# A change to a kernel

A Trainium2 kernel in raw Bass. Each change is traced through the code before it is run; then its result is given, and at the end why.

## The inputs

From the reference program:

~~~python
D_MODEL = 1024
BATCH = 1
SEQ = 512
DEPTH = 1
CONV_CH = D_MODEL
CONV_WIDTH = 31
HEAD_DIM = 64
N_Q_HEADS = 16
N_KV_HEADS = 2
GROUP = N_Q_HEADS // N_KV_HEADS
ATTN_W = N_Q_HEADS * HEAD_DIM
KV_W = N_KV_HEADS * HEAD_DIM
WINDOW = 128
BLOCK = 128
ROPE_THETA = 10000.0
PEER_HEADS = 8
N_KEYS = 128
N_EXPERTS = N_KEYS * N_KEYS
PEER_DKEY = 256
PEER_DHALF = PEER_DKEY // 2
PEER_TOPK = 16
PEER_CHUNK = 128
IN_COLS = 2 * CONV_CH + ATTN_W + 2 * KV_W + 2 * D_MODEL
EPS = 1e-6
NEG = -1e30
PLE_DIM = 256
D_FF = 2816
GLA_HEADS = 4
GLA_DK = 128
GLA_DV = 256
GLA_LOWRANK = 16
GLA_TAU = 16.0
GLA_CHUNK = 64
DSA_HEADS = 8
DSA_LATENT = 128
IDX_HEADS = 8
IDX_DIM = 64
TOPK_MAX = 256
Q_BLOCK = 128
REL_BUCKETS = 32
REL_MAX_DIST = 128
D_IN = sum(IN_SIZES)
_drawn_inputs = setup_inputs
def setup_inputs(seed=0):
    out = dict(first_inputs(seed))
    for name, value in second_inputs(seed + 1).items():
        if name != "x":
            out[name + "_2"] = value
    return out
def setup_inputs(seed=0):
    import zlib
    import numpy as np
    out = dict(_drawn_inputs(seed))
    spreads = {}
    factors = {'norm1_g': 4.358,
     'b_in': 5.183,
     'conv_b': 5.337,
     'conv_ln_g': 4.688,
     'conv_ln_b': 8.0,
     'attn_sinks': 8.0,
     'norm2_g': 5.932,
     'gla_alpha_b_2': 4.569,
     'gla_out_norm_2': 3.973,
     'ckv_norm_2': 6.699,
     'ffn2_norm_2': 3.331,
     'ple_norm_2': 6.674}
    for name, (base, spread) in spreads.items():
        noise = np.random.default_rng([zlib.crc32(name.encode()), seed]).standard_normal(out[name].shape)
        drawn = base * np.exp(spread * noise) if base else spread * noise
        out[name] = __import__('jax').numpy.asarray(drawn.astype(out[name].dtype))
    for name, factor in factors.items():
        out[name] = (out[name] * factor).astype(out[name].dtype)
    return out
~~~

## The kernel

This version passes the check below. Parts that the changes do not touch are left out, as marked.

~~~python
from contextlib import ExitStack
import numpy as np
import concourse.bass as bass
from concourse import mybir
F32 = mybir.dt.float32
BF16 = mybir.dt.bfloat16
F32R = mybir.dt.float32r
I32 = mybir.dt.int32
U32 = mybir.dt.uint32
ALU = mybir.AluOpType
ACT = mybir.ActivationFunctionType
AX = mybir.AxisListType
P = 128
S = 512
D = 1024
KT = D // P
NB = S // P
# ... lines 18 to 24 stand in the diff
DH = 8
SEL = 128
EPS = 1e-6
# ... lines 28 to 39 stand in the diff
    ("f2_in", 44), ("f2_out", 22), ("ple_proj", 2), ("ple_gate", 8),
]
START = {}
SLOTS = 0
for _name, _k in STREAM:
    START[_name] = SLOTS
    SLOTS += _k
COLS = [
    ("norm1", 8), ("b_glu", 16), ("b_q", 8), ("b_k", 2), ("b_gates", 16), ("conv_w", 8 * TAPS),
    ("conv_b", 8), ("ln_g", 8), ("ln_b", 8), ("norm2", 8), ("final1", 8), ("ffn1_n", 8),
# ... lines 50 to 58 left out
SQ = {"ident": 0, "mean": 128, "rot": 256, "iota": 384}
MAXD = 639
class Signal:
    def __init__(self, nc, ctx, name):
        self.sem = ctx.enter_context(nc.semaphore(name))
        self.n = 0
        self.first = 1
    def by_dma(self):
        self.first = 0
        return self
    def plan(self, k):
        base = self.n
        self.n += k
        return base
    def wait(self, e, value):
        e.wait_ge(self.sem, value + self.first)
def build(nc, a, out, stop=99, start=0):
    ctx = ExitStack()
    queues = {"pe": [], "act": [], "dve": [], "pool": [], "sp": []}
    def on(engine):
        def put(f):
            queues[engine].append(f)
            return f
        return put
    def sb(c, name, shape, dt=F32):
        return c.enter_context(nc.sbuf_tensor(name, shape, dt))
    def two_names(c, plain, rounded, shape):
        with ExitStack() as first:
            one = sb(first, plain, shape)
        return one, sb(c, rounded, shape, F32R)
# ... lines 89 to 91 left out
    def sig(name):
        if name not in signals:
            signals[name] = Signal(nc, ctx, "s_" + name)
        return signals[name]
    def tile(T, t):
        if isinstance(t, int):
            return T[:, t, :]
        return T[:, bass.ds(t, 1), :].rearrange("p a s -> p (a s)")
    def col(T, c):
        return T[:, c:c + 1] if isinstance(c, int) else T[:, bass.ds(c, 1)]
    def view(ap, *dims):
        return bass.AP(tensor=ap.tensor, offset=ap.offset, ap=[ap.ap[0], *[list(d) for d in dims]])
    X = sb(ctx, "x_res", [P, KT, S])
    H, Hh = two_names(ctx, "h_norm", "h_norm_hi", [P, KT, S])
    ring = sb(ctx, "ring", [P, RING, D])
# ... lines 107 to 110 left out
    PS = ctx.enter_context(nc.psum_tensor("ps", [P, 8, 512], F32))
# ... lines 112 to 114 left out
    iota = sq[:, SQ["iota"]:SQ["iota"] + P]
# ... lines 116 to 119 left out
    arrive = [ctx.enter_context(nc.semaphore(f"s_slot{r}")) for r in range(RING)]
    slot_done = sig("slot_done")
# ... lines 122 to 125 left out
    on("act")(lambda e: e.sem_inc(evac_act.sem, 4))
    on("dve")(lambda e: e.sem_inc(evac_dve.sem, 4))
# ... lines 128 to 130 left out
    on("dve")(lambda e: e.sem_inc(glu_done.sem, 2))
    glu_done.n = 2
    slot_done.n = 0
    @on("sp")
    def _(e):
        e.dma_start(cst[:, :], a["cols"]).then_inc(s_const.sem, 16)
        e.dma_start(X[:, :, :], a["xT"].rearrange("(k p) s -> p k s", p=P)).then_inc(s_const.sem, 16)
        e.dma_start(sq[:, :], a["squares"]).then_inc(s_const.sem, 16)
        for r in range(RING):
            e.dma_start(ring[:, r, :], a["stream"][r]).then_inc(arrive[r], 16)
        with e.Fori(1, total // RING) as i:
            for r in range(RING):
                slot_done.wait(e, (i - 1) * RING + r + 1)
                e.dma_start(ring[:, r, :], a["stream"][i * RING + r]).then_inc(arrive[r], 16)
        for n in range(total // RING * RING, total):
            slot_done.wait(e, n - RING + 1)
            e.dma_start(ring[:, n % RING, :], a["stream"][n]).then_inc(arrive[n % RING], 16)
    CONST_IN = 48
    s_held = sig("held")
    def held(e):
        e.sem_inc(s_held.sem, 1)
# ... lines 152 to 158 left out
            def f(e):
                e.drain().then_inc(phase.sem, 1)
                phase.wait(e, want)
            on(name)(f)
    def use_slot(e, n0, i, per, r):
        n = n0 + r
        e.wait_ge(arrive[n % RING], i * (16 * per // RING) + 16 * (n // RING + 1))
        return ring[:, n % RING, :]
    def tiles_of(slot):
        return slot.rearrange("p (k c) -> p k c", k=KT)
    s_hi, s_lo = sig("slot_hi"), sig("slot_lo")
    class Split:
        def __init__(self, m, name, first, count, buffers=RING):
            self.parts = sb(m, name, [P, buffers, 2, D], F32R)
            self.buffers = buffers
            self.base = s_hi.plan(count) - first
            s_lo.plan(count)
        def hi(self, e, i, per, n):
            b = n % self.buffers
            e.wait_ge(arrive[n % RING], i * (16 * per // RING) + 16 * (n // RING + 1))
            slot_done.wait(e, i * per + (n - self.buffers + 1))
            e.activation(self.parts[:, b, 0, :], ring[:, n % RING, :], ACT.Copy)\
                .then_inc(s_hi.sem, 1)
        def lo(self, e, i, per, n):
            b = n % self.buffers
            s_hi.wait(e, i * per + (n + self.base + 1))
            held(e)
            e.tensor_tensor(self.parts[:, b, 1, :], ring[:, n % RING, :],
                            self.parts[:, b, 0, :].bitcast(F32), ALU.subtract).then_inc(s_lo.sem, 1)
        def use(self, e, i, per, n):
            s_lo.wait(e, i * per + (n + self.base + 1))
            return [tiles_of(self.parts[:, n % self.buffers, v, :]) for v in range(2)]
        def lows(self, first, count):
            @on("pool")
            def _(e):
                self.loop(e, self.lo, first, count)
        def loop(self, e, f, first, count):
            if count >= 8:
                with e.Fori(0, count // 4) as i:
                    for r in range(4):
                        f(e, i, 4, first + r)
                first, count = first + count // 4 * 4, count % 4
# ... lines 201 to 207 stand in the diff
        n0 = START[name]
        fbase = free.n
        others = [(s, s.n) for s in (evac_act, evac_dve, glu_done)]
        def one(e, i, r):
            w = tiles_of(use_slot(e, n0, i, 4, r))
            free.wait(e, i * 4 + (fbase + r - 3))
            for k in range(KT):
                if first_wait and isinstance(i, int) and i == 0 and r == 0:
                    first_wait[0].wait(e, first_wait[1] + k + 1)
                m = e.matmul(PS[:, banks[r], :], w[:, k, :], rhs(k), start=k == 0, stop=k == KT - 1)
            m.then_inc(slot_done.sem, 1)
        @on("pe")
        def _(e):
            for s, v in others:
                s.wait(e, v)
            for r in range(min(4, n)):
                one(e, 0, r)
            if n >= 8:
                with e.Fori(1, n // 4) as i:
                    for r in range(4):
                        one(e, i, r)
        return n0
    def evacuate(engine, name, n, op, done, before=None, banks=(0, 1, 2, 3)):
        n0 = START[name]
        done.plan(n)
        @on(engine)
        def _(e):
            if before:
                before(e)
            def one(i, r):
                slot_done.wait(e, i * 4 + (n0 + r + 1))
# ... lines 239 to 249 left out
    def rms_norm(gain, dst=H, bank=7, ready=None, split=None):
        b_sq, b_mm, b_root, b_h, b_inv = (s_sq.plan(KT), s_sqmm.plan(KT), s_root.plan(1),
# ... lines 252 to 255 left out
        def _(e):
            for k in range(KT):
# ... lines 258 to 263 left out
                e.activation(norm_sq[:, k % 2, :], X[:, k, :], ACT.Square).then_inc(s_sq.sem, 1)
            s_sqmm.wait(e, b_mm + KT)
            if b_h:
                s_h.wait(e, b_h)
            e.activation(norm_r[:, :], PS[:, bank, :], ACT.Sqrt, bias=c_("eps")).then_inc(s_root.sem, 1)
            if split:
                for k in range(KT):
                    s_np.wait(e, b_np + k + 1)
                    e.activation(Hh[:, k, :], split[1][:, k % 4, :], ACT.Copy).then_inc(s_nh.sem, 1)
        @on("pe")
        def _(e):
            for k in range(KT):
                s_sq.wait(e, b_sq + k + 1)
                e.matmul(PS[:, bank, :], mean, norm_sq[:, k % 2, :], start=k == 0,
                         stop=k == KT - 1).then_inc(s_sqmm.sem, 1)
        @on("dve")
        def _(e):
# ... lines 281 to 283 left out
            if split:
                low, t = split
                for k in range(KT + 1):
# ... lines 287 to 290 left out
                    if k:
                        s_nh.wait(e, b_nh + k)
                        e.tensor_tensor(low[:, k - 1, :], t[:, (k - 1) % 4, :],
                                        Hh[:, k - 1, :].bitcast(F32), ALU.subtract).then_inc(s_h.sem, 1)
# ... lines 295 to 299 left out
    def finish(last=None):
# ... lines 301 to 313 left out
        seeded = [x.sem for x in signals.values() if x.first]
        queues["pool"].insert(0, lambda e: [e.sem_inc(x, 1) for x in seeded + [go]])
# ... lines 316 to 325 left out
    def glu(name, pairs, tmp, act, func, value, first_wait, split=None, low=None):
        n0 = START[name]
# ... lines 328 to 336 left out
        def _(e):
            for s, v in others:
                s.wait(e, v)
            def one(e, i, r):
                for j in range(2):
# ... lines 342 to 353 left out
                    m.then_inc(slot_done.sem, 1)
# ... lines 355 to 367 left out
        def _(e):
            def one(e, i, r):
                slot_done.wait(e, i * 4 + (n0 + 2 * r + 2))
                glu_gate.wait(e, i * 2 + (b_gate + r + 1))
                value(e, i * 2 + r, PS[:, 2 * r + 1, :], tmp[:, r, :]).then_inc(glu_done.sem, 1)
            loop(e, one)
# ... lines 374 to 378 left out
    def mixer1():
# ... lines 380 to 390 left out
        Sb = sb(m, "scores", [P, 2, NB, 2 * P])
# ... lines 392 to 395 left out
        bv = sb(m, "b_v", [P, P])
# ... lines 397 to 400 left out
        def _(e):
            e.dma_start(rb[:, :].bitcast(I32), a["positions"].partition_broadcast(P)).then_inc(s_in.sem, 16)
            e.dma_start(M[:, :, :], a["band_mask"]).then_inc(s_in.sem, 16)
            e.dma_start(sinks[:, :], a["sinks"].partition_broadcast(P)).then_inc(s_in.sem, 16)
            e.dma_start(bv[:, :], a["b_v"].partition_broadcast(P)).then_inc(s_in.sem, 16)
            s_const.wait(e, CONST_IN)
        s_zero = sig("m1_zero")
        @on("pool")
        def _(e):
            e.memset(U[:, :, 0:TAPS - 1], 0.0)
            e.memset(kz[:, :, :], 0.0)
            e.memset(V[:, 0, :], 0.0).then_inc(s_zero.sem, 1)
        on("pe")(lambda e: s_const.wait(e, CONST_IN))
        on("dve")(lambda e: s_const.wait(e, CONST_IN))
        b_h = rms_norm("norm1")
# ... lines 416 to 441 left out
        def _(e):
            for n, dst in enumerate((sin, cos)):
                s_ang.wait(e, n + 1)
                e.activation(dst[:, :], dst[:, :], ACT.Sin).then_inc(s_trig.sem, 1)
# ... lines 446 to 482 left out
        def _(e):
            for j in range(2):
                slot_done.wait(e, n_kv + j + 1)
                e.activation(O[:, j, :], PS[:, j, :], ACT.Identity, bias=c_("b_k", j))\
                    .then_inc(evac_act.sem, 1)
        @on("pool")
        def _(e):
            s_trig.wait(e, 2)
            for j in range(2):
                evac_act.wait(e, e_act + j + 1)
                e.tensor_tensor(qr[:, j, :], O[:, j, :], cos[:, :], ALU.mult).then_inc(s_kc.sem, 1)
# ... lines 494 to 529 left out
        def _(e):
# ... lines 531 to 539 left out
            def one(g, t, it, b):
# ... lines 541 to 553 left out
                for h in range(2):
                    s_ex.wait(e, t * 2 + (h + 1))
                    for c in range(2 * NB):
                        bank = (0 if h else 4) + c // 4
# ... lines 558 to 574 left out
        def _(e):
            s_kz.wait(e, 4)
            def one(g, t, it, b):
                s_qr.wait(e, t)
                e.tensor_tensor(ra[:, :], tile(Q, t), cos[:, :], ALU.mult).then_inc(s_aqc.sem, 1)
            tiles_loop(e, one)
        @on("dve")
        def _(e):
            def one(g, t, it, b):
# ... lines 584 to 588 left out
                e.tensor_tensor(qr[:, b, :], ra[:, :], rb[:, :], ALU.add).then_inc(s_qr.sem, 1)
                for h in range(2):
                    s_sc.wait(e, t * 2 + (h + 1))
                    mx, nm, ds = st[:, h, 0, :], st[:, h, 1, :], st[:, h, 2, :]
# ... lines 593 to 602 left out
                    e.tensor_scalar(ds, nm, col(sinks, t * 2 + h), None, ALU.add).then_inc(s_sm.sem, 1)
# ... lines 604 to 622 left out
        def _(e):
            def gate(t, j):
                slot_done.wait(e, t * 2 + (n_g + j + 1))
                e.activation(tile(G, t * 2 + j), PS[:, 7, :], ACT.Identity, bias=cd("b_gates", t * 2 + j))\
                    .then_inc(evac_act.sem, 1)
            def one(g, t, it, b):
# ... lines 629 to 636 left out
                for h in range(2):
                    s_tr.wait(e, t * 2 + (h + 1))
                    s_pv.wait(e, t * 2)
                    bank = 0 if h else 4
# ... lines 641 to 644 left out
                e.activation(tile(O, t), PS[:, 2, :], ACT.Copy).then_inc(s_oe.sem, 1)
# ... lines 646 to 648 left out
        def _(e):
            e.drain()
            with e.Fori(0, 2 * KT) as i:
                e.activation(tile(G, i), tile(G, i), ACT.Sigmoid).then_inc(s_sg.sem, 1)
# ... lines 653 to 658 left out
        def _(e):
            s_sg.wait(e, 2 * KT)
            with e.Fori(0, KT) as i:
                evac_act.wait(e, i + (ao + 1))
                e.tensor_tensor(tile(H, i), tile(H, i), tile(G, i + KT), ALU.mult).then_inc(s_ao.sem, 1)
# ... lines 664 to 666 left out
        def _(e):
            e.drain().then_inc(s_y.sem, 1)
            s_mu.wait(e, 1)
            for c in range(KT):
                e.tensor_tensor(Y[:, c, :], Y[:, c, :], PS[:, 5, :], ALU.subtract).then_inc(s_xc.sem, 1)
# ... lines 672 to 701 left out
        def merge(e, t, bank):
            e.tensor_tensor(tile(G, t), bank, tile(G, t), ALU.mult)
            e.drain()
            s_ao.wait(e, t + 1)
            return e.tensor_tensor(tile(Q, t), tile(G, t), tile(H, t), ALU.add)
        evacuate("dve", "conv_out", KT, merge, evac_dve)
        pe_gemm("w_out", KT, lambda k: Q[:, k, :], (evac_dve, merged), free=evac_dve)
        evac_add("w_out", KT)
        barrier()
# ... lines 711 to 724 stand in the diff
        raw = sb(sc, "peer_scores", [P, 8, NKEY])
# ... lines 726 to 731 stand in the diff
        idx, idxf = sb(sc, "top_index", [P, 8, TOPK], U32), sb(sc, "top_index_f", [P, 8, TOPK])
        best = sb(sc, "best", [P, NB, TOPK])
        pos = sb(sc, "best_pos", [P, NB, TOPK], U32)
        pa, pb = sb(sc, "pos_row", [P, NB, TOPK], U32), sb(sc, "pos_col", [P, NB, TOPK], U32)
        gsum = sb(sc, "gate_sum", [P, NB * PH])
# ... lines 737 to 786 stand in the diff
                for c in range(n):
                    e.max(vals[:, c, 0:8], values(c))
                e.drain()
                for c in range(n):
                    e.max_index(index[:, c, 0:8], vals[:, c, 0:8], values(c))
                    e.match_replace(left[:, c, :], vals[:, c, 0:8], values(c), TAKEN)
                e.drain()
                for c in range(n):
# ... lines 795 to 833 left out
        def _(e):
# ... lines 835 to 846 left out
            for v in range(3):
                s_tt.wait(e, v + 1)
                e.tensor_copy(TT[:, v, :] if v < 2 else gate_row[:, :], PS[:, v, :]).then_inc(s_tabT.sem, 1)
            e.tensor_copy(iota_b[:, :], iota)
            for v in range(3):
                e.drain()
                e.tensor_copy(gp[:, v, :], gate_row[:, :])
                e.drain()
                if v < 2:
                    e.tensor_tensor(gate_row[:, :], gate_row[:, :], gp[:, v, :], ALU.subtract)
        @on("act")
        def _(e):
            s_gx.wait(e, 1)
            v = T[:, 2, :, :]
            e.activation(v, v, ACT.Exp).then_inc(s_ge.sem, 1)
        @on("pe")
        def _(e):
            s_tab.wait(e, 1)
            s_qe.wait(e, 2 * PH)
            for v in range(3):
                for n in range(NB):
                    mm = e.transpose(PS[:, v, n * P:(n + 1) * P], T[:, v, n, :], ident)
# ... lines 869 to 993 stand in the diff
    def ffn(n):
        m = ExitStack()
        F = [sb(m, f"ffn{n}_hidden_{v}", [P, FT, S], F32R) for v in ("hi", "lo")]
        low = sb(m, f"ffn{n}_x_lo", [P, KT, S], F32R)
        tmp = sb(m, f"ffn{n}_tmp", [P, 4, S])
        n0, nd = START[f"f{n}_in"], START[f"f{n}_out"]
        split = Split(m, f"ffn{n}_slots", n0, 3 * FT)
        split.lows(n0, 3 * FT)
        on("act")(lambda e: [split.hi(e, 0, 4, n0 + r) for r in range(2)])
        b_h = rms_norm(f"ffn{n}_n", split=(low, tmp))
        first = glu_done.n
        def hidden(e, p, bank, t):
            e.tensor_tensor(t, bank, t, ALU.mult)
# ... lines 1007 to 1013 left out
        def _(e):
            def slot(i, r, first_, last):
                glu_done.wait(e, i * 4 + (first + r + 1))
                w = split.use(e, i, 4, nd + r)
                x = [tile(F[v], i * 4 + r) for v in range(2)]
                for d in range(KT):
                    if first_ and d < 4:
                        glu_done.wait(e, first + FT)
                    mm = product3(e, PS[:, d, :], w, d, x, first_, last)
                mm.then_inc(slot_done.sem, 1)
# ... lines 1024 to 1033 left out
        def _(e):
            slot_done.wait(e, nd + FT)
            for d in range(KT):
                e.scalar_tensor_tensor(out=X[:, d, :], in0=PS[:, d, :], scalar=0.5, in1=X[:, d, :],
                                       op0=ALU.mult, op1=ALU.add).then_inc(evac_dve.sem, 1)
# ... lines 1039 to 1041 left out
    def mixer2():
# ... lines 1043 to 1062 left out
        def _(e):
            e.dma_start(alw, a["alpha_w"]).then_inc(s_in.sem, 16)
            e.dma_start(lmask[:, :, :], a["level_mask"]).then_inc(s_in.sem, 16)
            e.dma_start(tri[:, :], a["causal"]).then_inc(s_in.sem, 16)
        b_h = rms_norm("mix_n")
# ... lines 1068 to 1072 left out
        on("dve")(lambda e: e.sem_inc(s_acc.sem, 2))
# ... lines 1074 to 1077 left out
        def _(e):
            s_h.wait(e, b_h + KT)
# ... lines 1080 to 1088 left out
            mm.then_inc(slot_done.sem, 1)
            for j in range(6):
# ... lines 1091 to 1093 left out
                mm.then_inc(slot_done.sem, 1)
# ... lines 1095 to 1113 left out
        def _(e):
            slot_done.wait(e, nh + 1)
            e.activation(gaT, PS[0:16, 0, :], ACT.Copy).then_inc(s_hd.sem, 1)
            e.activation(iw[:, :, :].rearrange("p n h -> p (n h)"), PS[:, 1, 0:32], ACT.Copy,
                         scale=8 ** -0.5).then_inc(s_hd.sem, 1)
            for j, dst in enumerate([ikT] + [iqT[:, t, :] for t in range(4)] + [ckvT[:, :]]):
                slot_done.wait(e, nh + j + 2)
                e.activation(dst, PS[:, 2 + j, :], ACT.Copy).then_inc(s_hd.sem, 1)
# ... lines 1122 to 1193 left out
        def _(e):
            with e.Fori(0, 2) as i:
                for r in range(4):
                    slot_done.wait(e, i * 4 + (n_qk + r + 1))
                    e.activation(tile(qk, i * 4 + r), PS[:, r, :], ACT.Copy,
                                 scale=1.0 if r % 2 else P ** -0.5).then_inc(evac_act.sem, 1)
# ... lines 1200 to 1215 left out
        def _(e):
            for c in range(2):
                slot_done.wait(e, nv + 4 * c + 4)
                for n in range(NB):
                    e.activation(v[:, n, c * 512:(c + 1) * 512], PS[:, 4 * c + n, :], ACT.Copy)\
                        .then_inc(evac_act.sem, 1)
# ... lines 1222 to 1289 left out
        def _(e):
            s_la.wait(e, 1)
            with e.Fori(0, GH) as h:
# ... lines 1293 to 1340 left out
                for n in range(1, NB - 1):
                    e.drain()
                    ins = e.scalar_tensor_tensor(
# ... lines 1344 to 1350 left out
                for n in range(NB):
                    ins = e.tensor_scalar(ot[:, n, :], PS[:, 4 + n // 2, (n % 2) * GDV:(n % 2 + 1) * GDV],
# ... lines 1353 to 1372 left out
        def _(e):
            def gate(h, r):
                slot_done.wait(e, h * 8 + (nw + r + 1))
                e.activation(tile(wide, h * 8 + r), PS[:, 6 + r % 2, :], ACT.Copy)\
                    .then_inc(evac_act.sem, 1)
# ... lines 1378 to 1410 left out
        LO = [0, P, 3 * P, 6 * P, 10 * P]
# ... lines 1412 to 1417 left out
        BS = sb(ds_, "bias_and_selection", [P, 10 * P])
        L = sb(ds_, "dsa_logits", [P, 10 * P])
# ... lines 1420 to 1434 left out
        def _(e):
# ... lines 1436 to 1451 left out
            with e.Fori(0, 2) as i:
                for r in range(4):
                    h = i * 4 + r
                    d_nm.wait(e, h + 1)
                    for n in range(NB):
                        seg = L[:, LO[n]:LO[n + 1]]
                        ins = e.activation(seg, seg, ACT.Exp, bias=dst_[:, 0, n:n + 1],
# ... lines 1459 to 1466 left out
        def _(e):
# ... lines 1468 to 1473 left out
            with e.Fori(0, DH) as h:
# ... lines 1475 to 1479 left out
                for n in range(NB):
                    ins = e.tensor_tensor(BS[:, LO[n]:LO[n + 1]],
# ... lines 1482 to 1486 left out
        def _(e):
# ... lines 1488 to 1493 left out
            with e.Fori(0, 2) as i:
                for r in range(4):
# ... lines 1496 to 1510 left out
                    mm.then_inc(slot_done.sem, 1)
# ... lines 1512 to 1530 left out
        def _(e):
# ... lines 1532 to 1536 left out
            with e.Fori(0, 2) as i:
                for r in range(4):
# ... lines 1539 to 1542 left out
                    for n in range(NB):
                        ins = e.scalar_tensor_tensor(
                            out=L[:, LO[n]:LO[n + 1]], in0=PS[:, LB[n], OFF[n]:OFF[n] + (n + 1) * P],
                            scalar=P ** -0.5, in1=BS[:, LO[n]:LO[n + 1]], op0=ALU.mult, op1=ALU.add)
                    ins.then_inc(d_l.sem, 1)
                    e.drain()
                    for n in range(NB):
                        ins = e.tensor_reduce(dst_[:, 0, n:n + 1], L[:, LO[n]:LO[n + 1]], AX.X,
                                              ALU.max, negate=True)
                    ins.then_inc(d_nm.sem, 1)
# ... lines 1553 to 1556 left out
                    for n in range(NB):
                        seg = L[:, LO[n]:LO[n + 1]]
                        ins = e.tensor_scalar(seg, seg, dst_[:, 2, n:n + 1], None, ALU.mult)
                    ins.then_inc(d_nrm.sem, 1)
                    slot_done.wait(e, i * 4 + (ng + r + 1))
# ... lines 1562 to 1578 left out
    def ple():
# ... lines 1580 to 1588 left out
        def _(e):
            s_pin.wait(e, 16)
            for j in range(2):
# ... lines 1592 to 1598 left out
                mm.then_inc(slot_done.sem, 1)
        @on("act")
        def _(e):
            for t in range(KT):
                slot_done.wait(e, npj + t // 4 + 1)
                e.activation(pp[:, t, :], PS[:, t % 7, :], ACT.Copy).then_inc(s_pp.sem, 1)
        b_h = rms_norm("ple_n")
        on("pe")(lambda e: s_pp.wait(e, KT))
        pe_gemm("ple_gate", KT, lambda k: H[:, k, :], (s_h, b_h))
        g0 = evac_act.n
# ... lines 1609 to 1612 left out
        def _(e):
            e.drain()
            for t in range(KT):
                evac_act.wait(e, g0 + t + 1)
                e.tensor_tensor(gt[:, t, :], gt[:, t, :], pp[:, t, :], ALU.mult)
                e.drain()
                e.tensor_tensor(X[:, t, :], X[:, t, :], gt[:, t, :], ALU.add).then_inc(s_pl.sem, 1)
# ... lines 1620 to 1630 left out
def tiles(w, K=KT):
    n = w.shape[1] // P
    return w.reshape(K, P, n, P).transpose(2, 1, 0, 3).reshape(n, P, K * P)
def columns(v):
    return v.reshape(-1, P).T
def stream_parts(i):
    w_in = i["w_in"][0]
    val, gate, q, k, v, gates = (w_in[:, s:e] for s, e in (
        (0, 1024), (1024, 2048), (2048, 3072), (3072, 3200), (3200, 3328), (3328, 5376)))
    yield "glu", np.stack([tiles(gate), tiles(val)], 1).reshape(16, P, D)
    yield "q", tiles(q)
    yield "kv", tiles(np.concatenate([k[:, :64], k[:, :64], k[:, 64:], k[:, 64:], v], 1))
    yield "gates", tiles(gates)
    yield "attn_o", tiles(i["w_attn_o"][0])
    yield "conv_out", tiles(i["w_conv_out"][0])
# ... lines 1646 to 1652 stand in the diff
            yield f"u{q_}", u[q_ * JQ:(q_ + 1) * JQ]
        yield f"v{q_}", v[q_].reshape(JQ, P, D)
def stream_parts2(i):
    for n in (1, 2):
        w = i[f"ffn{n}_w_in_2"][0]
        yield f"f{n}_in", np.stack([tiles(w[:, :FT * P]), tiles(w[:, FT * P:])], 1).reshape(-1, P, D)
        yield f"f{n}_out", i[f"ffn{n}_w_out_2"][0].reshape(FT, P, D)
    w = i["mix_w_in_2"][0]
    at = np.cumsum([0, 512, 512, 1024, 1024, 16, 1024, 128, 512, 64, 8, 2048])
    gq, gk, gv, gr, ga, dq, dkv, iq, ik, iw, gates = (w[:, s:e] for s, e in zip(at[:-1], at[1:]))
    yield "misc", tiles(np.concatenate([ga, iw, np.zeros((D, P - 24), np.float32)], 1))
    yield "ik", tiles(np.concatenate([ik, ik], 1))
    yield "iq", tiles(iq)
    yield "dkv", tiles(dkv)
    yield "gqk", np.stack([tiles(gq), tiles(gk)], 1).reshape(8, P, D)
# ... lines 1668 to 1674 left out
def level_masks():
    s_, t_ = np.arange(P)[:, None], np.arange(P)[None]
# ... lines 1677 to 1742 left out
~~~

## The check

Each version is built for the chip and then run in the instruction-level simulator with its race detector on. The run must end, and the outputs must be finite and agree with the reference within bounds. A version can fail by a data race, a semaphore race, a deadlock, NaN or inf, wrong values, a read of memory that it has not written, or a refusal by the build. The simulator fills memory that was never written with NaN and refuses most reads of bytes that still belong to an earlier tile.

## Change 1, to the kernel above

~~~diff
--- before.py
+++ after.py
@@ -18,7 +18,7 @@
 TAPS = 31
 HEADS, HD = 16, 64
 PH, NKEY, TOPK = 8, 128, 16
-NQ = 4
+NQ = 8
 JQ = NKEY // NQ
 FT = 2816 // P
 GH, GDV = 4, 256
@@ -28,12 +28,14 @@
 NEG = -1e30
 TAKEN = -3e38
 RING = 4
+THREE = ((0, 0), (0, 1), (1, 0))
 TWO_PI = 6.283185307179586
 MAGIC = 12582912.0
 STREAM = [
     ("glu", 16), ("q", 8), ("kv", 3), ("gates", 16), ("attn_o", 8), ("conv_out", 8), ("w_out", 8),
-    ("peer_q_u0", 48), ("u1", 32), ("v0", 32), ("u2", 32), ("v1", 32), ("u3", 32),
-    ("v2", 32), ("v3", 32),
+    ("peer_q_u0", 32), ("u1", 16),
+    *[(f"{kind}{q_ + 2 * (kind == 'u')}", 16) for q_ in range(6) for kind in "vu"],
+    ("v6", 16), ("v7", 16),
     ("f1_in", 44), ("f1_out", 22),
     ("misc", 1), ("ik", 1), ("iq", 4), ("dkv", 1), ("gqk", 8), ("gv", 8), ("wide2", 32),
     ("gla_out", 8), ("dsa_out", 8), ("mix_out", 8),
@@ -201,7 +203,7 @@
             for r in range(count):
                 f(e, 0, 4, first + r)
     def product3(e, psum, w, k, x, start, stop):
-        for v, (a_, b_) in enumerate(((0, 0), (0, 1), (1, 0))):
+        for v, (a_, b_) in enumerate(THREE):
             mm = e.matmul(psum, w[a_][:, k, :], x[b_], start=start and v == 0, stop=stop and v == 2)
         return mm
     def pe_gemm(name, n, rhs, first_wait=None, free=evac_act, banks=(0, 1, 2, 3)):
@@ -711,14 +713,11 @@
         m.close()
     def peer():
         m = ExitStack()
-        A0 = sb(m, "experts_0", [P, JQ, S])
+        low = sb(m, "peer_x_lo", [P, KT, S], F32R)
+        A, A_lo = two_names(m, "experts", "experts_lo", [P, 2 * JQ, S])
         TT = sb(m, "picks_T", [P, 2, S])
         gate_row = norm_r
-        gp = sb(m, "gate_parts", [P, 3, S], BF16)
-        iota_b = sb(m, "iota_bf16", [P, P], BF16)
-        hot_i = sb(m, "key1_one_hot", [P, 2, 16, P], BF16)
-        hot_e = sb(m, "key2_one_hot", [P, 16, JQ], BF16)
-        hot_j = sb(m, "gate_at_key2", [P, 2, 3, 16, JQ], BF16)
+        split = Split(m, "peer_slots", START["peer_q_u0"], START["f1_in"] - START["peer_q_u0"], 2)
         sc = ExitStack()
         keysT = sb(sc, "sub_keys_T", [P, 2 * PH, NKEY])
         qh = sb(sc, "peer_q", [P, 2, S])
@@ -726,6 +725,8 @@
         work = sb(sc, "scores_left", [P, 8, NKEY])
         cand = sb(sc, "sums", [P, NB, TOPK * TOPK])
         cand2 = sb(sc, "sums_left", [P, NB, TOPK * TOPK])
+        with ExitStack() as only_norm:
+            normed = sb(only_norm, "normed", [P, 4, S])
         eq_a, eq_b = sb(sc, "row_hot", [P, NB * TOPK, TOPK]), sb(sc, "col_hot", [P, NB * TOPK, TOPK])
         T = sb(sc, "picks", [P, 3, NB, PH * TOPK])
         top = sb(sc, "top", [P, 8, TOPK])
@@ -737,50 +738,51 @@
         s_keys = sig("peer_keys").by_dma()
         s_qe, s_psc, s_top, s_u = [sig("peer_" + x) for x in ("q_out", "scores", "top", "u_out")]
         on("act")(lambda e: e.dma_start(keysT[:, :, :], a["keysT"]).then_inc(s_keys.sem, 16))
-        b_h = rms_norm("norm2")
         nq = START["peer_q_u0"]
+        on("act")(lambda e: split.hi(e, 0, 4, nq))
+        split.lows(nq, 33)
+        b_h = rms_norm("norm2", split=(low, normed))
         def heads_loop(e, one):
             with e.Fori(0, PH // 2) as i:
                 for b in range(2):
                     one(i, i * 2 + b, b)
         on("pe")(lambda e: (s_keys.wait(e, 16), s_h.wait(e, b_h + KT)))
+        x = lambda k: (Hh[:, k, :], low[:, k, :])
         @on("pe")
         def _(e):
             def product(bank, w):
                 for k in range(KT):
-                    mm = e.matmul(PS[:, bank, :], w[:, k, :], H[:, k, :], start=k == 0, stop=k == KT - 1)
+                    mm = product3(e, PS[:, bank, :], w, k, x(k), k == 0, k == KT - 1)
                 mm.then_inc(slot_done.sem, 1)
             def one(i, h, b):
-                def scores(c):
+                for c in range(2):
+                    w = split.use(e, i, 8, nq + 4 * b + c)
+                    s_qe.wait(e, h * 2)
+                    product(c, w)
+                for c in range(2):
                     s_qe.wait(e, h * 2 + (c + 1))
                     s_top.wait(e, h)
                     for n in range(NB):
                         mm = e.matmul(PS[:, 2 + c, n * P:(n + 1) * P], qh[:, c, n * P:(n + 1) * P],
                                       tile(keysT, h * 2 + c), start=True, stop=True)
                     mm.then_inc(s_psc.sem, 1)
-                for c in range(2):
-                    w = tiles_of(use_slot(e, nq, i, 12, 6 * b + c))
-                    s_qe.wait(e, h * 2)
-                    product(c, w)
-                for r in range(4):
-                    if r in (0, 1):
-                        scores(r)
-                    w = tiles_of(use_slot(e, nq, i, 12, 6 * b + 2 + r))
-                    s_u.wait(e, h * 4)
-                    product(4 + r, w)
+                    w = split.use(e, i, 8, nq + 4 * b + 2 + c)
+                    s_u.wait(e, h * 2)
+                    product(4 + c, w)
             heads_loop(e, one)
         @on("act")
         def _(e):
             def one(i, h, b):
                 for c in range(2):
-                    slot_done.wait(e, i * 12 + (nq + 6 * b + c + 1))
+                    split.hi(e, i, 8, nq + 4 * b + c + 1)
+                    slot_done.wait(e, i * 8 + (nq + 4 * b + c + 1))
                     s_psc.wait(e, h * 2)
                     e.activation(qh[:, c, :], PS[:, c, :], ACT.Copy).then_inc(s_qe.sem, 1)
-                for r in range(4):
-                    slot_done.wait(e, i * 12 + (nq + 6 * b + 3 + r))
-                    e.activation(tile(A0, h * 4 + r), PS[:, 4 + r, :], ACT.Gelu).then_inc(s_u.sem, 1)
+                for r in range(2):
+                    split.hi(e, i, 8, nq + 4 * b + 3 + r)
+                    slot_done.wait(e, i * 8 + (nq + 4 * b + 3 + r))
+                    e.activation(tile(A, h * 2 + r), PS[:, 4 + r, :], ACT.Gelu).then_inc(s_u.sem, 1)
             heads_loop(e, one)
-        s_u.plan(JQ)
         @on("dve")
         def _(e):
             def top16(values, left, vals, index, n):
@@ -869,125 +871,212 @@
                 mm.then_inc(s_tt.sem, 1)
         on("act")(lambda e: s_tt.wait(e, 3))
         sc.close()
-        A1 = sb(m, "experts_1", [P, JQ, S])
-        A = [A0, A1]
-        s_hot, s_wm, s_g, s_ve = [sig("w_" + x) for x in ("one_hot", "product", "gated", "v_out")]
-        on("pe")(lambda e: e.sem_inc(s_wm.sem, 4))
+        gp = sb(m, "gate_parts", [P, 3, S], BF16)
+        iota_b = sb(m, "iota_bf16", [P, P], BF16)
+        hot_i = sb(m, "key1_one_hot", [P, 2, 16, P], BF16)
+        hot_e = sb(m, "key2_one_hot", [P, 16, JQ], BF16)
+        hot_j = sb(m, "gate_at_key2", [P, 2, 3, 16, JQ], BF16)
+        G_hi = sb(m, "gated_hi", [P, JQ, S], F32R)
+        s_hot, s_wm, s_g, s_ve, s_gh, s_gl = [sig("w_" + x_) for x_ in (
+            "one_hot", "product", "gated", "v_out", "gated_hi", "gated_lo")]
+        GROUPS = S // 16
+        on("pe")(lambda e: e.sem_inc(s_wm.sem, 2))
         on("dve")(lambda e: e.sem_inc(s_g.sem, 2))
-        s_wm.n, s_g.n = 4, 2
-        u_ready, g_ready = {0: s_u.n}, {}
-        def u_slot(e, q, base, i, r):
-            w = tiles_of(use_slot(e, START[f"u{q}"], i, 4, r))
-            s_u.wait(e, i * 4 + (base + r - 1))
+        class Group:
+            def __init__(self, q0, o):
+                self.q0, self.o = q0, o
+                self.A = A[:, q0 % 2 * JQ:(q0 % 2 + 1) * JQ, :]
+                self.A_lo = A_lo[:, q0 % 2 * JQ:(q0 % 2 + 1) * JQ, :]
+            def at(self, per, x_):
+                return self.o * (2 * per) + x_ + per * self.q0
+        def slot_parts(e, n0, o, i, r):
+            s_lo.wait(e, o * 64 + i * 4 + (n0 + r + split.base + 1))
+            return [split.parts[:, (n0 + r) % 2, v, :] for v in range(2)]
+        def u_slot(e, u, n0, i, r):
+            w = [tiles_of(p_) for p_ in slot_parts(e, n0, u.o, i, r)]
+            s_u.wait(e, u.at(JQ, i * 4 + (r - 1)))
             for k in range(KT):
-                mm = e.matmul(PS[:, 4 + r % 2, :], w[:, k, :], H[:, k, :], start=k == 0,
-                              stop=k == KT - 1)
+                mm = product3(e, PS[:, 4 + r % 2, :], w, k, x(k), k == 0, k == KT - 1)
             mm.then_inc(slot_done.sem, 1)
-        def v_slot(e, q, base, dh, i, r, first, last):
-            n0 = START[f"v{q}"]
-            n = n0 + r
-            e.wait_ge(arrive[n % RING], dh * 64 + i * 16 + 16 * (n // RING + 1))
-            w = ring[:, n % RING, :].rearrange("p (j c) -> p j c", j=2)
+        def v_slot(e, v, n0, s_):
+            dh, t = s_ // 8, s_ % 8
+            w = slot_parts(e, n0, v.o, 0, s_)
+            if dh == 0:
+                s_gl.wait(e, v.at(JQ, 2 * t + 2))
             for j in range(2):
+                g_ = (G_hi[:, 2 * t + j, :], v.A_lo[:, 2 * t + j, :])
                 for d in range(4):
-                    if first and r == 0 and j == 0:
-                        s_ve.wait(e, dh * 4 + base)
-                    mm = e.matmul(PS[:, d, :], w[:, j, d * P:(d + 1) * P],
-                                  tile(A[q % 2], i * 8 + (2 * r + j)),
-                                  start=first and r == 0 and j == 0, stop=last and r == 3 and j == 1)
+                    if t == 0 and j == 0:
+                        s_ve.wait(e, v.at(8, d + 1 if dh else 0))
+                    at = j * (D // 2) + d * P
+                    for y, (a_, b_) in enumerate(THREE):
+                        mm = e.matmul(PS[:, d, :], w[a_][:, at:at + P], g_[b_],
+                                      start=t == 0 and j == 0 and y == 0,
+                                      stop=t == 7 and j == 1 and y == 2)
             mm.then_inc(slot_done.sem, 1)
-        def w_group(e, bw, bg, g, r):
-            s_g.wait(e, g + (bg - 1))
+        def w_group(e, w, g, parity):
+            s_g.wait(e, w.at(GROUPS, g + 1))
+            s_hot.wait(e, w.at(GROUPS, g + 1))
             for u in range(16):
-                if u % 4 == 0:
-                    s_hot.wait(e, g * 4 + (bw + u // 4 + 1))
                 for v in range(3):
-                    mm = e.matmul(PS[:, 6 + r % 2, u * JQ:(u + 1) * JQ], hot_i[:, r % 2, u, :],
-                                  hot_j[:, r % 2, v, u, :], start=v == 0, stop=v == 2)
-                if u % 4 == 3:
-                    mm.then_inc(s_wm.sem, 1)
-        def hot_and_gate(e, q, bw, bwm, g, r):
+                    mm = e.matmul(PS[:, 6 + parity, u * JQ:(u + 1) * JQ], hot_i[:, parity, u, :],
+                                  hot_j[:, parity, v, u, :], start=v == 0, stop=v == 2)
+            mm.then_inc(s_wm.sem, 1)
+        def one_hots(e, w, g, parity):
             s0 = g * 16
-            tj = TT[:, 1, bass.ds(s0, 16)].unsqueeze(2).broadcast_to([P, 16, JQ])
-            e.tensor_tensor(hot_e[:, :, :], tj,
-                            view(iota[:, q * JQ:(q + 1) * JQ], [0, 16], [1, JQ]), ALU.is_equal)
-            e.drain()
-            s_wm.wait(e, g * 4 + (bwm - 4))
-            for v in range(3):
-                e.tensor_tensor(hot_j[:, r % 2, v, :, :], hot_e[:, :, :],
-                                gp[:, v, bass.ds(s0, 16)].unsqueeze(2).broadcast_to([P, 16, JQ]),
-                                ALU.mult)
-            for u in range(16):
-                ins = e.tensor_scalar(hot_i[:, r % 2, u, :], iota_b[:, :],
-                                      TT[:, 0, bass.ds(s0 + u, 1)], None, ALU.is_equal)
-                if u % 4 == 3:
-                    ins.then_inc(s_hot.sem, 1)
-            s_wm.wait(e, g * 4 + (bwm + 4))
-            At = A[q % 2][:, :, bass.ds(s0, 16)]
-            e.tensor_tensor(At, PS[:, 6 + r % 2, :].rearrange("p (s j) -> p j s", j=JQ), At,
-                            ALU.mult).then_inc(s_g.sem, 1)
-        def window(kind, q, wq):
-            bu, bv = s_u.n, s_ve.n
-            if wq is not None:
-                bw, bwm, bg = s_hot.plan(128), s_wm.plan(128), s_g.plan(32)
-                g_ready[wq] = s_g.n
-            if kind == "u":
-                s_u.plan(JQ)
-                u_ready[q] = s_u.n
-                @on("pe")
-                def _(e):
-                    with e.Fori(0, JQ // 4) as i:
-                        for r in range(4):
-                            u_slot(e, q, bu, i, r)
-                            if wq is not None:
-                                w_group(e, bw, bg, i * 4 + r, r)
-                @on("act")
-                def _(e):
-                    with e.Fori(0, JQ // 4) as i:
-                        for r in range(4):
-                            slot_done.wait(e, i * 4 + (START[f"u{q}"] + r + 1))
-                            e.activation(tile(A[q % 2], i * 4 + r), PS[:, 4 + r % 2, :], ACT.Gelu)\
-                                .then_inc(s_u.sem, 1)
-                if wq is not None:
-                    @on("dve")
-                    def _(e):
-                        s_u.wait(e, u_ready[wq])
-                        with e.Fori(0, 8) as i:
-                            for r in range(4):
-                                hot_and_gate(e, wq, bw, bwm, i * 4 + r, r)
-            else:
-                s_ve.plan(8)
-                @on("pe")
-                def _(e):
-                    s_g.wait(e, g_ready[q])
-                    with e.Fori(0, 2) as dh:
-                        def body(i, first, last):
-                            for r in range(4):
-                                v_slot(e, q, bv, dh, i, r, first, last)
-                                if wq is not None:
-                                    w_group(e, bw, bg, dh * 16 + i * 4 + r, r)
-                        body(0, True, False)
-                        with e.Fori(1, 3) as i:
-                            body(i, False, False)
-                        body(3, False, True)
-                @on("dve")
-                def _(e):
-                    if wq is not None:
-                        s_u.wait(e, u_ready[wq])
-                    with e.Fori(0, 2) as dh:
-                        if wq is not None:
-                            with e.Fori(0, 4) as i:
-                                for r in range(4):
-                                    hot_and_gate(e, wq, bw, bwm, dh * 16 + i * 4 + r, r)
-                        slot_done.wait(e, dh * 16 + (START[f"v{q}"] + 16))
-                        for d in range(4):
-                            e.tensor_tensor(tile(X, dh * 4 + d), PS[:, d, :], tile(X, dh * 4 + d),
-                                            ALU.add).then_inc(s_ve.sem, 1)
+            first_key = w.o * (2 * JQ) + w.q0 * JQ
+            e.drain()
+            e.tensor_tensor(hot_e[:, :, :],
+                            TT[:, 1, bass.ds(s0, 16)].unsqueeze(2).broadcast_to([P, 16, JQ]),
+                            iota_b[:, bass.ds(first_key, JQ)].unsqueeze(1).broadcast_to([P, 16, JQ]),
+                            ALU.is_equal)
+            e.drain()
+            s_wm.wait(e, w.at(GROUPS, g + 1))
+            held(e)
+            e.tensor_tensor(hot_i[:, parity, :, :],
+                            TT[:, 0, bass.ds(s0, 16)].unsqueeze(2).broadcast_to([P, 16, P]),
+                            view(iota_b[:, :], [0, 16], [1, P]), ALU.is_equal)
+            e.tensor_tensor(hot_j[:, parity, :, :, :],
+                            view(hot_e[:, 0, :], [0, 3], [1, 16 * JQ])
+                            .rearrange("p v (s j) -> p v s j", j=JQ),
+                            gp[:, :, bass.ds(s0, 16)].unsqueeze(3).broadcast_to([P, 3, 16, JQ]),
+                            ALU.mult).then_inc(s_hot.sem, 1)
+        def gate(e, w, g, parity):
+            s_wm.wait(e, w.at(GROUPS, g + 3))
+            held(e)
+            At = w.A[:, :, bass.ds(g * 16, 16)]
+            e.tensor_tensor(At, PS[:, 6 + parity, 0:16 * JQ].rearrange("p (s j) -> p j s", j=JQ),
+                            At, ALU.mult).then_inc(s_g.sem, 1)
+        def g_hi(e, v, j):
+            s_g.wait(e, v.at(GROUPS, GROUPS + 2))
+            e.activation(G_hi[:, j, :], v.A[:, j, :], ACT.Copy).then_inc(s_gh.sem, 1)
+        def g_lo(e, v, j):
+            s_gh.wait(e, v.at(JQ, j + 1))
+            held(e)
+            e.tensor_tensor(v.A_lo[:, j, :], v.A[:, j, :], G_hi[:, j, :].bitcast(F32),
+                            ALU.subtract).then_inc(s_gl.sem, 1)
+        class Window:
+            def __init__(self, kind, q0, w0=None, g0=0, per_slot=1, early=False, ahead=None):
+                self.kind, self.q0, self.w0, self.g0 = kind, q0, w0, g0
+                self.per, self.early, self.ahead = per_slot, early, ahead
+                self.n0 = START[f"{kind}{q0}"]
+            def groups(self, s_):
+                if self.w0 is None or (self.early and s_ == 15):
+                    return []
+                n = 2 * self.per if self.early and s_ == 14 else self.per
+                return [(self.per * s_ + t, (self.per * s_ + t) % 2) for t in range(n)]
+            def beside(self, e, o, f, i, r, regular):
+                if self.w0 is None:
+                    return
+                w = Group(self.w0, o)
+                if regular:
+                    for g, parity in self.groups(r):
+                        f(e, w, i * (4 * self.per) + (self.g0 + g), parity)
+                else:
+                    for g, parity in self.groups(4 * i + r):
+                        f(e, w, self.g0 + g, parity)
+            def steps(self, e, body):
+                with e.Fori(0, 3) as i:
+                    for r in range(4):
+                        body(i, r, True)
+                for r in range(4):
+                    body(3, r, False)
+            def pe(self, e, o):
+                q = Group(self.q0, o)
+                if self.kind == "u":
+                    def body(i, r, regular):
+                        u_slot(e, q, self.n0, i, r)
+                        self.beside(e, o, w_group, i, r, regular)
+                    self.steps(e, body)
+                else:
+                    for s_ in range(16):
+                        v_slot(e, q, self.n0, s_)
+                        self.beside(e, o, w_group, s_ // 4, s_ % 4, False)
+            def next_hi(self, e, o, i, r):
+                n = self.n0 + r + 1
+                if isinstance(i, int) and n + 4 * i == START["f1_in"]:
+                    return
+                e.wait_ge(arrive[n % RING], o * 256 + i * 16 + 16 * (n // RING + 1))
+                slot_done.wait(e, o * 64 + i * 4 + (n - 1))
+                e.activation(split.parts[:, n % 2, 0, :], ring[:, n % RING, :], ACT.Copy)                    .then_inc(s_hi.sem, 1)
+            def next_lo(self, e, o, i, r):
+                n = self.n0 + r + 1
+                if isinstance(i, int) and n + 4 * i == START["f1_in"]:
+                    return
+                s_hi.wait(e, o * 64 + i * 4 + (n + split.base + 1))
+                held(e)
+                e.tensor_tensor(split.parts[:, n % 2, 1, :], ring[:, n % RING, :],
+                                split.parts[:, n % 2, 0, :].bitcast(F32), ALU.subtract)                    .then_inc(s_lo.sem, 1)
+            def parts(self, e, o, i, r, regular, weights, gated):
+                weights(e, o, i, r)
+                s_ = None if regular else 4 * i + r
+                if self.kind == "v" and s_ < 7:
+                    for j in range(2):
+                        gated(e, Group(self.q0, o), 2 * s_ + 2 + j)
+                if s_ == 15 and self.ahead is not None:
+                    for j in range(2):
+                        gated(e, Group(self.ahead, o), j)
+            def act(self, e, o):
+                q = Group(self.q0, o)
+                if self.kind == "u":
+                    def body(i, r, regular):
+                        self.parts(e, o, i, r, regular, self.next_hi, g_hi)
+                        slot_done.wait(e, o * 64 + i * 4 + (self.n0 + r + 1))
+                        e.activation(tile(q.A, i * 4 + r), PS[:, 4 + r % 2, :], ACT.Gelu)                            .then_inc(s_u.sem, 1)
+                    self.steps(e, body)
+                else:
+                    for s_ in range(16):
+                        self.parts(e, o, s_ // 4, s_ % 4, False, self.next_hi, g_hi)
+            def pool(self, e, o):
+                if self.kind == "u":
+                    self.steps(e, lambda i, r, regular:
+                               self.parts(e, o, i, r, regular, self.next_lo, g_lo))
+                else:
+                    for s_ in range(16):
+                        self.parts(e, o, s_ // 4, s_ % 4, False, self.next_lo, g_lo)
+            def dve(self, e, o):
+                if self.w0 is not None:
+                    s_u.wait(e, Group(self.w0, o).at(JQ, JQ))
+                    held(e)
+                if self.kind == "u":
+                    def body(i, r, regular):
+                        for f in (one_hots, gate):
+                            self.beside(e, o, f, i, r, regular)
+                    self.steps(e, body)
+                else:
+                    for s_ in range(16):
+                        if self.w0 is not None:
+                            self.beside(e, o, one_hots, s_ // 4, s_ % 4, False)
+                        if s_ in (8, 15):
+                            dh = int(s_ == 15)
+                            slot_done.wait(e, o * 64 + (self.n0 + 8 * dh + 8))
+                            for d in range(4):
+                                e.tensor_tensor(X[:, dh * 4 + d, :], PS[:, d, :],
+                                                X[:, dh * 4 + d, :], ALU.add).then_inc(s_ve.sem, 1)
+                        if self.w0 is not None:
+                            self.beside(e, o, gate, s_ // 4, s_ % 4, False)
                     e.drain()
         on("pe")(lambda e: s_tabT.wait(e, 3))
-        for kind, q, wq in (("u", 1, 0), ("v", 0, 1), ("u", 2, None), ("v", 1, 2), ("u", 3, None),
-                            ("v", 2, 3), ("v", 3, None)):
-            window(kind, q, wq)
+        HALF = GROUPS // 2
+        before = [Window("u", 1, 0, 0, 2, early=True, ahead=0)]
+        middle = []
+        for q0 in range(2):
+            middle += [Window("v", q0, q0 + 1),
+                       Window("u", q0 + 2, q0 + 1, HALF, early=True, ahead=q0 + 1)]
+        after = [Window("v", 6, 7, 0, 2, early=True, ahead=7), Window("v", 7)]
+        for name in ("pe", "act", "dve", "pool"):
+            def windows(e, name=name):
+                def run(w, o):
+                    {"pe": w.pe, "act": w.act, "dve": w.dve, "pool": w.pool}[name](e, o)
+                for w in before:
+                    run(w, 0)
+                with e.Fori(0, 3) as o:
+                    for w in middle:
+                        run(w, o)
+                for w in after:
+                    run(w, 0)
+            on(name)(windows)
+        s_ve.n = NQ * 8
         rms_norm("final1", dst=X, ready=(s_ve, s_ve.n - KT))
         barrier()
         m.close()
@@ -1646,7 +1735,7 @@
     yield "w_out", tiles(i["w_out"][0])
     u = i["peer_u"][0].reshape(NKEY, NKEY, KT, P).transpose(1, 3, 2, 0).reshape(NKEY, P, D)
     pq = tiles(i["w_peer_q"][0]).reshape(PH, 2, P, D)
-    yield "peer_q_u0", np.concatenate([pq, u[:JQ].reshape(PH, 4, P, D)], 1).reshape(48, P, D)
+    yield "peer_q_u0", np.concatenate([pq, u[:JQ].reshape(PH, 2, P, D)], 1).reshape(32, P, D)
     v = i["peer_v"][0].reshape(NKEY, NQ, JQ // 2, 2, 2, D // 2).transpose(1, 4, 2, 0, 3, 5)
     for q_ in range(NQ):
         if q_:
~~~

### Trace

1. Hunks in order.
 - `NQ = 8` makes `JQ = 16`. `THREE` is added. `STREAM` is re-cut to 16-slot windows, with 32 for `peer_q_u0`.
 - `product3` reads `THREE`.
 - `peer()` allocations: `low`, the aliased pair `A`/`A_lo`, and a 2-buffer `Split`. `normed` aliases `eq_a`/`eq_b`. `gp`, `iota_b` and the hot tiles move behind `sc.close()`, and `G_hi` is new.
 - Heads loop: 4 slots per head, banks 0-5, `s_qe`, `s_psc`, `s_top`, `s_u`.
 - Windows: `Group`/`Window` classes, banks 0-7, `s_hot`, `s_wm`, `s_g`, `s_gh`, `s_gl`, `s_ve`, `s_hi`, `s_lo`.
 - Stream packing: 2 `u` slots per head.

2. Stream positions. Before the peer part: 16+8+3+16+8+8+8 = 67. `u1` starts at 99, v0 115, u2 131, v1 147, u3 163, v2 179. One middle trip is therefore 64 slots. v6 is at 307, v7 at 323, `f1_in` at 339. The total of 272 equals the old 48+7·32. `pq` with `u[:JQ].reshape(PH, 2, P, D)` gives four slots per head, matching `nq + 4 * b + ...`. For `v`, the transpose gives (half, pair, key, j, c), which matches `dh, t = s_ // 8, s_ % 8` and `at = j * (D // 2) + d * P`.

3. Space per partition. New m-level tiles: 16+64+4+16 = 100 KiB. After `sc.close()`: 3+0.25+8+0.5+3+32 = 46.75, so 146.75 KiB. The old peer had 128+4+3+0.25+8+1+6 = 150.25, so this phase shrinks. The sc phase is 100 plus 42 for the large tiles plus about 2.7 for the printed small ones. 5 KiB remains below the old peak.

4. Do the moved tiles overwrite live bytes? `gp`, `iota_b` and `hot_i` lie on `keysT` and `qh`. The vector queue writes them after `s_tt.wait`. PE reaches those transposes after all score matmuls, and the Trainium skill (TensorE) states that matmuls complete in program order. `G_hi` covers `T`; its writer, act, has `s_tt.wait(e, 3)` and later `s_g.wait`. The closure naming `iota_b` runs only at finish, when the name is bound. `normed` is 8 KiB and so are `eq_a`+`eq_b`. Its last reads are the act copies (`s_nh`, waited on by dve) and dve's own subtractions, ahead of the top-k work.

5. Heads, h=0. Act makes hi(67), then hi(68) with `slot_done` 67, copies qh0 after 68, makes hi(69) after 68, copies qh1 after 69, makes hi(70), runs gelu after 70, makes hi(71) after 70, runs gelu after 71. PE slot 69 needs hi(69), issued before act needs slot 69 done. No circle. Last head, i=3, b=1, r=1: n = 67+24+8 = 99, the first slot of u1. That is 33 hi parts against `split.lows(nq, 33)`: 32 in the loop and one after. `arrive` advances 32 per trip for 8 slots, correct. Bank 4 waits `s_u` ≥ 2h, so both previous gelus are done.

6. Could the pool queue be stuck behind its 33 lows? Lows need only `s_hi`. Whether the omitted top-k lines use pool is not visible; the printed ones are dve lines.

7. Hi and lo over the windows. `next_hi` waits `slot_done` n-1, which frees the parts buffer of slot n-2. The `arrive` term `o * 256 + i * 16` is 16 ring rounds per 64 slots. The count is 33+16+192+16+15 = 272, with v7's last call returning at 327+12 = 339. It equals the planned count, so the ffn bases hold.

8. Group counts. `s_wm` and `s_g` are seeded with 2. `one_hots(g)` waits g+1, so w_group g-2 is done and the parity is free. `w_group(g)` waits `s_g` g+1, so gate g-2 has read its bank. `gate(g)` waits g+3, its own product. With `at`, w0=2 at o=2 gives base 6·32. All exact.

9. Does the early doubling at slot 14 deadlock? For v6, groups 28..31: dve runs four `one_hots` before any gate. one_hots(31) needs w_group(29), which needs gate(27) and one_hots(29), both earlier. w_group(30) waits gate(28), which dve runs next. For u1 it is the same; for per=1, groups 30 and 31 are shorter still. Then act at slot 15 waits for all gates, and PE has issued all groups after slot 14. PE slot 15 needs only 14 gelus of that window. That settles the cycle.

10. v window, middle trip. PE slot 0 needs `s_gl` 2, supplied at slot 15 of the previous window. Slot t needs j=2t, 2t+1, produced at act/pool step t-1, whose `next_hi` needs only slots up to t-2. Dve at step 8: one_hots(8) needs w_group(6), then the evacuation waits for slots 0-7. PE slot 8 waits `s_ve` d+1, then supplies group 8 for the gate. At step 15, one_hots(15) precedes the wait on slot 15 and the gate follows. v6 at step 8 needs w_group(15), issued after slot 7. The order holds.

11. `G_hi` and `A` reuse. In v6, act writes `G_hi` 0 and 1 for group 7 after all gates, hence after PE slot 14. Slot 15 reads only tiles 14 and 15. In v7, step 0's `next_hi` waits for all v6 slots before further writes. `A_lo` is `A` in place: act reads it, `s_gh`, pool subtracts, `s_gl`. The next gelu into that half waits for a u slot behind every v slot. u(q+2) and w(q+1) use opposite halves.

12. Operands. `hot_j` uses three free dimensions in each operand, within the 3-D patterns that the Trainium skill gives for the two-tensor vector form. `hot_e` is read after a drain, and the opening drain covers its overwrite; a wait or an explicit drain is needed because the skill denies that same-queue order makes a read after write safe. Key base: q0=2, o=2 gives 96; q0=7 gives 112. Pool touches SBUF only. `G_hi`, `A_lo` and the parts are F32R with 512 columns per matmul.

13. PSUM starts. `start` is set only at t=0, j=0, y=0 per bank 0-3 and half. Banks 6/7 hold sequential, finished groups at columns 0-255. Banks 0-2 are released by `s_tabT`. The final norm's bank 7 write follows `s_ve` above 56, behind the last gate on dve.

14. Values: dropping only lo·lo leaves errors near fp32. A flipped top-k pick remains a small risk. `s_ve.n = 64` equals 8 windows of 8.

15. No fault found. The riskiest new access is the early write of `G_hi` 0 and 1 during the last slot of v6; `s_g.wait(e, v.at(GROUPS, GROUPS + 2))` closes it. Residual risk lies in unseen top-k lines and builder limits. The forecast is a pass.

Verdict before the run: it passes the check (chance of passing: 82 in 100).

### Result

The version passed the check.

## Why change 1 passed

A near version failed with a data race:

~~~text
RaceCondition: Single-core race (core 0)
READ(ffn1_slots) without proper synchronization with prior op WRITE(ffn1_slots) which is Activation instruction #768, but this READ is only synchronized with Activation instructions through #767.
Prior Instruction I-12487 : ACT Activation wait:S[s_slot_done]>=337 out=[dt.float32r@ffn1_slots_set+6144:[[8192, 128], [1, 1024]]] in=[dt.float32@ring_set+3072:[[4096, 128], [1, 1024]], 0, 1, 0] func=ActivationFunctionType.Copy  update:S[s_slot_hi]++1
[cut]
~~~

From that version to this one:

~~~diff
--- before.py
+++ after.py
@@ -995,5 +995,5 @@
             def next_hi(self, e, o, i, r):
                 n = self.n0 + r + 1
-                if n == START["f1_in"]:
+                if isinstance(i, int) and n + 4 * i == START["f1_in"]:
                     return
                 e.wait_ge(arrive[n % RING], o * 256 + i * 16 + 16 * (n // RING + 1))
@@ -1002,5 +1002,5 @@
             def next_lo(self, e, o, i, r):
                 n = self.n0 + r + 1
-                if n == START["f1_in"]:
+                if isinstance(i, int) and n + 4 * i == START["f1_in"]:
                     return
                 s_hi.wait(e, o * 64 + i * 4 + (n + split.base + 1))
@@ -1038,4 +1038,5 @@
                 if self.w0 is not None:
                     s_u.wait(e, Group(self.w0, o).at(JQ, JQ))
+                    held(e)
                 if self.kind == "u":
                     def body(i, r, regular):
~~~

The easiest place to break is the end of window `v7`. `Split(m, "peer_slots", ...)` plans `s_hi` and `s_lo` for 272 slots, 67 to 338, and the ffn bases are built on that count. The windows convert one slot ahead, so the last step of `v7` must convert nothing.

That step calls `next_hi` with `i` = 3, `r` = 3, so `n` = 323 + 4 = 327 and `n + 4 * i` = 339 = `START["f1_in"]`. The passing guard, `isinstance(i, int) and n + 4 * i == START["f1_in"]`, returns there, in `next_lo` too.

The near version tested `n == START["f1_in"]`. In `v7`, `n` never exceeds 327, so a 273rd increment reached each semaphore.

The message fits. Its write waits for `s_slot_done` >= 337 and reads ring slot 3. That is `Split.hi` for slot 339 with four buffers: 339 - 4 + 1 = 336, plus `first`. With `s_hi` one too high, a wait for that slot passes on the increment before, so it does not cover Activation instruction #768. The reader is not named; it is likely Pool's `lo`.

The deciding rule is the code's own count: increments must equal `plan(count)`. The near diff also adds `held(e)` on the vector queue; nothing in the message ties it to the race.

The trace in hindsight. The forecast was right. Step 7 decided it: 33+16+192+16+15 = 272 parts, "v7's last call returning at 327+12 = 339", equal to the planned count, "so the ffn bases hold". That is exactly the count the near version breaks. Step 15 named another access, the early `G_hi` write, as riskiest.



Step 6 rested partly on left-out top-k lines. The pass settles that doubt for the build and the simulator, along with the flipped top-k pick of step 14 on these inputs. It settles nothing about a chip.

To carry over. When a look-ahead conversion increments semaphores whose later waits use planned counts, evaluate its stop condition with the real last arguments, including the loop term, and check that the total increments equal the plan.
